# A change to a kernel

A Trainium2 kernel in raw Bass. Each change is traced through the code before it is run; then its result is given, and at the end why.

## The inputs

From the reference program:

~~~python
D_MODEL = 1024
BATCH = 1
SEQ = 512
DEPTH = 1
HEAD_DIM = 64
D_ATTN = D_MODEL // 2
D_RWKV = D_MODEL - D_ATTN
N_Q_HEADS = D_ATTN // HEAD_DIM
N_KV_HEADS = max(1, N_Q_HEADS // 4)
Q_PER_KV = N_Q_HEADS // N_KV_HEADS
D_KV = N_KV_HEADS * HEAD_DIM
WINDOW = 128
BLOCK = 128
N_BUCKETS = 32
MAX_DISTANCE = 128
N_RWKV_HEADS = D_RWKV // HEAD_DIM
LORA_DECAY = 64
LORA_ICLR = 64
LORA_GATE = 128
RWKV_COLS = 3 * D_RWKV + LORA_DECAY + LORA_ICLR + LORA_GATE
RWKV_SPLITS = (D_RWKV, 2 * D_RWKV, 3 * D_RWKV, 3 * D_RWKV + LORA_DECAY, 3 * D_RWKV + LORA_DECAY + LORA_ICLR)
D_IN = D_ATTN + 2 * D_KV + RWKV_COLS
D_FF = 4 * D_MODEL
CONV_WIDTH = 3
NORM_EPS = 1e-6
GN_EPS = 64e-5
NEG_INF = -1e30
DEPTH_2 = 2
ROT_DIM = HEAD_DIM // 4
ROPE_THETA = 500000.0
Q_BLOCK = 128
EPS = 1e-6
FOX_HEADS = D_MODEL // (2 * HEAD_DIM)
FOX_WIDTH = FOX_HEADS * HEAD_DIM
FOX_FGATE_BIAS = 3.0
DIFF_V_DIM = 2 * HEAD_DIM
DIFF_HEADS = D_MODEL // (2 * DIFF_V_DIM)
DSA_NOPE = HEAD_DIM - ROT_DIM
def setup_inputs(seed=0):
    out = dict(first_inputs(seed))
    for name, value in second_inputs(seed + 1).items():
        if name != "x":
            out[name + "_2"] = value
    return out
def setup_inputs(seed=0):
    import zlib
    import numpy as np
    out = dict(_drawn_inputs(seed))
    spreads = {}
    factors = {'norm_mix_post': 2.691,
     'norm_ffn_pre': 2.943,
     'norm_ffn_post': 3.988,
     'sinks': 4.297,
     'ln_x_g': 3.039,
     'attn_norm_2': 3.798,
     'ffn_norm_2': 4.288,
     'final_norm_2': 2.848,
     'ev_fgate_b_2': 5.496,
     'ev_lambda_q1_2': 3.653,
     'ev_lambda_k1_2': 2.684,
     'ev_subln_2': 7.25,
     'od_kv_norm_2': 8.0,
     'ffn_conv_b_2': 4.213}
    for name, (base, spread) in spreads.items():
        noise = np.random.default_rng([zlib.crc32(name.encode()), seed]).standard_normal(out[name].shape)
        drawn = base * np.exp(spread * noise) if base else spread * noise
        out[name] = __import__('jax').numpy.asarray(drawn.astype(out[name].dtype))
    for name, factor in factors.items():
        out[name] = (out[name] * factor).astype(out[name].dtype)
    return out
~~~

## The kernel

This version passes the check below. Parts that the changes do not touch are left out, as marked.

~~~python
from contextlib import ExitStack, contextmanager
import math
import numpy as np
import concourse.bass as bass
from concourse import mybir
ALU = mybir.AluOpType
ACT = mybir.ActivationFunctionType
AX = mybir.AxisListType
F32 = mybir.dt.float32
F32R = mybir.dt.float32r
P = 128
D = 1024
KD = D // P
S = 512
NT = S // P
HD = 64
NH = 8
C = 64
# ... lines 19 to 27 left out
GN_EPS = 64e-5
EHALF = math.exp(-0.5)
TURNED, BEFORE, UPTO, EYE = LEVELS, LEVELS + 1, LEVELS + 2, LEVELS + 3
CST = {}
# ... lines 32 to 47 left out
        lo, hi = CST[name]
        c[:a.shape[0], lo:hi] = a
    i = np.arange(P)
    row, col = i[:, None], i[None, :]
# ... lines 52 to 66 left out
    put("inside", np.tile(np.arange(S) % C != 0, (P, 1)))
# ... lines 68 to 86 left out
    def by(self, ins):
        ins.then_inc(self.h, 1)
        self.n += 1
        return ins
class Chain:
    def __init__(self, eng, signal, turn=None):
        self.eng, self.s, self.turn = eng, signal, turn
    def __call__(self, ins):
        self.s.by(ins)
        self.eng.wait_ge(self.s.h, self.s.n if self.turn is None else self.turn + self.s.n)
# ... lines 97 to 100 left out
def _program(nc, a, out, whole):
    names = [0]
    def sb(ctx, name, shape, dt=F32, side=None):
        names[0] += 1
        return ctx.enter_context(nc.sbuf_tensor(f"{name}_{names[0]}", shape, dt, side=side))
    here, stale, clear = [], [], []
    def sig(name, kept=False):
        names[0] += 1
        h = clear.pop() if clear and not kept else whole.enter_context(nc.semaphore(f"{name}_{names[0]}"))
        if not kept:
            here.append(h)
        return Signal(h)
    @contextmanager
    def stage(params=None):
        with nc.Block() as block:
            yield block
            old = list(stale)
            @block.gpsimd
            def _(pool):
                for h in old:
                    pool.sem_clear(h)
                if params:
                    params(pool)
        clear.extend(stale)
        stale[:] = here
        here.clear()
    banks = whole.enter_context(nc.psum_tensor("banks", [P, 8, 512], F32))
    bank = [banks[:, i, :] for i in range(8)]
# ... lines 129 to 131 left out
    ident, ones, pair = (cst[:, i * P:(i + 1) * P] for i in range(3))
    cosT, sinT = sb(whole, "cosT", [P, S]), sb(whole, "sinT", [P, S])
    NROW = 116
    pcol = sb(whole, "pcol", [P, NROW])
# ... lines 136 to 140 left out
        feed["hi"], feed["lo"] = (sb(feed["scope"], n, [P, KD, S], F32R, "right") for n in ("xhi", "xlo"))
# ... lines 142 to 144 left out
    vec, rows_of = {}, []
    at = 0
# ... lines 147 to 156 left out
        vec[name] = at
# ... lines 158 to 160 left out
    def col(name, m=0):
        return pcol[:, vec[name] + m:vec[name] + m + 1]
    RAW, CUT, AHEAD = 2, 4, 2
# ... lines 164 to 181 left out
    ORDER1 = ["K", ("q", 0), "V", ("p", 12), ("p", 13), ("q", 1), ("p", 4), ("p", 5), ("p", 6), ("q", 2),
              ("p", 7), ("p", 0), ("p", 1), ("q", 3), ("p", 2), ("p", 3), ("p", 8), ("p", 9), ("p", 10), ("p", 11)]
# ... lines 184 to 220 left out
        for dst, src in plan[s](raw[s % RAW]):
# ... lines 222 to 242 left out
    def three_passes(pe, acc, b, n, hi, lo, first, last, ready=None):
        for k in range(n):
            if ready:
                pe.wait_ge(ready.h, k + 1)
            pe.matmul(acc, whi[b][:, k, :], hi(k), start=first and k == 0, stop=False)
            pe.matmul(acc, whi[b][:, k, :], lo(k), start=False, stop=False)
            mm = pe.matmul(acc, wlo[b][:, k, :], hi(k), start=False, stop=last and k == n - 1)
        return mm
    act_chain, dve_chain = sig("act_chain", True), sig("dve_chain", True)
    def cst_dma(sp, dst, name, signal, rows_=P):
        lo, hi = CST[name]
        sp.dma_start(dst, a["cst"][0:rows_, lo:hi]).then_inc(signal.h, 16)
# ... lines 255 to 291 left out
            self.st = sb(ctx, "st", [P, 3, NT * n])
# ... lines 293 to 316 left out
        def of(self, q=0):
# ... lines 318 to 328 left out
        def root(self, act):
            pass
# ... lines 331 to 353 left out
        def root(self, act):
            act.preload_act_table_set("sqrt_and_others")
            self.first.act(act)
# ... lines 357 to 448 left out
    def project(n, dst, lead=None, side=None, post=None, before=None, begun=0):
        s0 = state["s"]
        hi, lo, rs = feed["hi"], feed["lo"], feed["rs"]
# ... lines 452 to 457 left out
            def pool_part(pool):
                u = 0
                for m in range(n):
                    split_lo(pool, s0 + m + AHEAD)
                    if m == lag and lead:
                        pool.wait_ge(lead.known.h, 1)
                    for _ in range(2 if m >= lag else 0):
                        if u <= m:
                            pool.wait_ge(free.h, u + 1)
                            scaled.by(pool.tensor_tensor(dst(u), dst(u), rs, ALU.mult))
                            u += 1
# ... lines 469 to 592 left out
    def project_out(oT, scale, mixed=None, make_side=None, gain=None):
        s0, n = state["s"], KD
        nk = KD if mixed is None else KD // 2
        to = xT if mixed is None else mixed
        free, moved, uppered, lowered, squared, summed = (sig(x) for x in ("free", "moved", "uppered", "lowered", "squared", "summed"))
        with ExitStack() as ctx:
            hi, lo = sb(ctx, "hi", [P, nk, S], F32R), sb(ctx, "lo", [P, nk, S], F32R)
            sq, acc = sb(ctx, "sq", [P, 2, S]), feed["acc"]
            lead = HeadNorm(ctx, oT, hi, lo, gain) if gain else Cut(nk, oT[:, KD - nk:KD, :], hi, lo)
            side = make_side(ctx) if make_side else Side()
            def pool_part(pool):
                for m in range(n):
                    split_lo(pool, s0 + m + AHEAD)
# ... lines 606 to 656 left out
                        dve.scalar_tensor_tensor(feed["lo"][:, m - 1, :], xT[:, m - 1, :], col(scale[0], scale[1] + m - 1),
                                                 feed["hi"][:, m - 1, :].bitcast(F32), ALU.mult, ALU.subtract).then_inc(lowered.h, 1)
# ... lines 659 to 664 left out
    def ffn(w_up, ff, w_down, conv, first, pairs, parts, func, add, acc_to, make_lead=None, tail=None):
        hi, lo, rs, acc = feed["hi"], feed["lo"], feed["rs"], feed["acc"]
# ... lines 667 to 694 left out
            def pool_part(pool):
                with pool.Fori(0, ups - 1) as i:
                    for j in range(4):
                        lo_in_loop(pool, up0 + j + AHEAD, i, KD, 4)
                w_lo.n += 4 * (ups - 1)
                for s in range(dn0 - 4 + AHEAD, dn0 + AHEAD):
                    split_lo(pool, s)
                with pool.Fori(0, dns - 1) as i:
                    for j in range(DN):
                        lo_in_loop(pool, dn0 + j + AHEAD, i, height[dn0 + j + AHEAD], DN)
                w_lo.n += DN * (dns - 1)
                for s in range(end - DN + AHEAD, end + AHEAD):
                    split_lo(pool, s)
# ... lines 708 to 882 left out
        def __init__(self, maps, w, values, out, bias=None, bar=None, paired=False, sticking=False):
            self.maps, self.w, self.values, self.out, self.bias, self.bar = maps, w, values, out, bias, bar
            self.paired, self.sticking, self.heads = paired, sticking, 1 if paired else 2
    def attend(units, lam=None):
        U = len(units)
        SETS, TURN, COPY, SUM = 2, 3, 4, 5
        scored, ready, barred, exped, inved, scanned, normed, halved, merged, flipped, ptaken, weighed, otaken = (
            sig(n) for n in ("scored", "ready", "barred", "exped", "inved", "scanned", "normed", "halved", "merged", "flipped", "ptaken",
                             "weighed", "otaken"))
# ... lines 892 to 900 left out
        with ExitStack() as ctx:
# ... lines 902 to 907 left out
            def pool_part(pool):
                for u, x in enumerate(units):
                    e, w = ex[u % 4], x.w
                    if x.sticking:
                        pool.wait_ge(scanned.h, sticks.index(u) + 1)
                        normed.by(pool.tensor_tensor(e[:, :, 0:w - 1], e[:, :, 0:w - 1], rest[u % 2][:, :, 1:w], ALU.mult))
                    elif x.paired:
                        pool.wait_ge(inved.h, softs.index(u) + 1)
                        n = pairs.index(u)
                        if n >= 2:
                            pool.wait_ge(merged.h, n - 1)
                        halved.by(pool.tensor_scalar(half[n % 2][:, 0:w], e[:, 1, 0:w], mx[u % 4][:, 2, 1:2], lam, ALU.mult, ALU.mult))
                    else:
                        pool.wait_ge(inved.h, softs.index(u) + 1)
                        for g in range(2):
                            ins = pool.tensor_scalar(e[:, g, 0:w], e[:, g, 0:w], mx[u % 4][:, 2, g:g + 1], None, ALU.mult)
                        normed.by(ins)
# ... lines 925 to 1007 left out
            def _(act):
                if pairs:
                    act.preload_act_table_set("natural_log_exp_and_others")
                for i in range(U + COPY):
# ... lines 1012 to 1018 left out
                    if i < U:
# ... lines 1020 to 1022 left out
                        if x.sticking:
                            b0, n = 2 * (i % SETS), sticks.index(i)
                            act.wait_ge(barred.h, n + 1)
                            if n >= 2:
                                act.wait_ge(scanned.h, n - 1)
                            z = banks[:, b0:b0 + 2, 0:w]
                            act.activation(sm[i % 2][:, :, 0:w], z, ACT.Sigmoid, scale=-HD ** -0.5)
                            ins = act.activation(ex[i % 4][:, :, 0:w], z, ACT.Sigmoid, scale=HD ** -0.5)
                            ready.by(ins)
                        else:
                            act.wait_ge(ready.h, i + 1)
                            for g in range(2):
# ... lines 1035 to 1142 stand in the diff
            with ExitStack() as c2:
# ... lines 1144 to 1147 left out
                ahi, alo = (sb(c2, n, [P, 4, S], F32R, "right") for n in ("ahi", "alo"))
# ... lines 1149 to 1156 stand in the diff
                    for kind in ("p", "tt", "t") if l < LEVELS - 1 else ("p", "tt"):
# ... lines 1158 to 1167 left out
                def at(q, hh):
# ... lines 1169 to 1176 left out
                    return x.rearrange("p (q h n) -> p q h n", q=2, h=4)
# ... lines 1178 to 1183 stand in the diff
                        pool.wait_ge(seeded.h, 2 * t + 1)
                        pool.tensor_tensor(four(Tt[:, t, :]), four(Tt[:, t, :]), mask(EYE), ALU.add).then_inc(seeded.h, 1)
                    for kk_ in range(4):
                        pool.wait_ge(uppered.h, kk_ + 1)
                        pool.tensor_tensor(alo[:, kk_, :], attended[:, kk_, :], ahi[:, kk_, :].bitcast(F32), ALU.subtract).then_inc(lowered.h, 1)
                    for c in range(NCH):
                        split_lo(pool, s0 + c + AHEAD)
# ... lines 1191 to 1196 left out
                def _(pe):
                    for n, (kind, t, l) in enumerate(order):
# ... lines 1199 to 1214 left out
                            wait_taken(pe, where["w", t, 0])
# ... lines 1216 to 1221 stand in the diff
                                    mm = pe.transpose(two[j][:, m * P:(m + 1) * P], src[:, m, b * P:(b + 1) * P], ident)
# ... lines 1223 to 1252 left out
                        return mm
# ... lines 1254 to 1259 stand in the diff
                        for hh in range(4):
# ... lines 1261 to 1263 left out
                        mm.then_inc(read.h, 1)
                        if c == 0 and t >= 1:
                            pe.wait_ge(otk.h, t)
# ... lines 1267 to 1301 left out
                def _(dve):
# ... lines 1303 to 1321 left out
                    for ch in range(NCH):
# ... lines 1323 to 1330 left out
                        if ch < NCH - 1:
                            dve.wait_ge(kv_.h, ch + 1)
                            chain(dve.tensor_tensor(zn[:, :, :], bank[2][:, 0:HALF].rearrange("p (a b) -> p a b", a=4), z[:, ch % 4, :, :], ALU.add))
                            dve.tensor_tensor(z[:, (ch + 1) % 4, :, :], zn[:, :, :],
                                              pc[:, :, ch:ch + 1].broadcast_to([P, 4, HD]), ALU.mult).then_inc(z_done.h, 1)
                @block.scalar
                def _(act):
                    for kk_ in range(4):
                        act.activation(ahi[:, kk_, :], attended[:, kk_, :], ACT.Copy).then_inc(uppered.h, 1)
                    for n, (kind, t, l) in enumerate(order):
                        if kind not in BY_ACT:
                            continue
                        act.wait_ge(made.h, n + 1)
# ... lines 1344 to 1349 stand in the diff
                        else:
                            ins = act.activation(four({"t": T, "y": nt, "u": u0}[kind][:, t, :]), both(pr), ACT.Copy)
                        ins.then_inc(copied.h, 1)
                    for ch in range(NCH):
# ... lines 1354 to 1356 left out
                        act.activation(f[:, ch, :], bank[3][:, :], ACT.Copy).then_inc(ftaken.h, 1)
                        if c:
                            act.wait_ge(summed.h, t + 1)
# ... lines 1360 to 1368 stand in the diff
                @block.sync
                def _(sp):
                    sp.dma_start(wgu, a["w_gate_up"][0]).then_inc(got.h, 16)
# ... lines 1372 to 1417 stand in the diff
        def __init__(self, ctx):
# ... lines 1419 to 1421 left out
        def sp(self, sp):
            for dst, w, b in [(self.c1row[:, :, :], a["conv_w"][0], a["conv_b"][0:1])] \
                    + [(self.c2row[:, l, :, :], a["ffn_conv_w_2"][l], a["ffn_conv_b_2"][l:l + 1]) for l in range(2)]:
                sp.dma_start(dst[:, 0:3, :], w.rearrange("t (m p) -> m t p", p=P)).then_inc(self.s_c.h, 16)
# ... lines 1426 to 1440 left out
        def dve_after(self, dve, chain, m):
# ... lines 1442 to 1447 left out
            if m == self.ANGLES:
# ... lines 1449 to 1457 stand in the diff
            shifted = r[:, :, :].rearrange("p a b -> p (a b)").rearrange("p (h x) -> p h x", h=NH)
            prow, sq = sb(ctx, "prow", [P, P]), sb(ctx, "sq", [P, 2, S])
            table, hot, row = sb(ctx, "table", [BUCKETS + 1, NH]), sb(ctx, "hot", [BUCKETS + 1, RLEN]), sb(ctx, "row", [NH, RLEN])
            flip, bias = sb(ctx, "flip", [P, P]), sb(ctx, "bias", [P, NH, 2 * P])
            sinks, nsinks, keepmix = sb(ctx, "sinks", [P, NH]), sb(ctx, "nsinks", [P, NH]), sb(ctx, "keepmix", [P, 14])
            qT, kd, vT, vt = sb(ctx, "qT", [P, PAIRS, S]), sb(ctx, "kd", [P, S]), sb(ctx, "vT", [P, S]), sb(ctx, "vt", [P, NT, P])
            sm = [sb(ctx, f"sm{i}", [P, 2, 2 * P + 1]) for i in range(2)]
            ex = [sb(ctx, f"ex{i}", [P, 2, 2 * P + 1]) for i in range(2)]
# ... lines 1466 to 1471 stand in the diff
            rowed, copied, packed, turned, taken, uppered, ready, squared, summed = (
                sig(x) for x in ("rowed", "copied", "packed", "turned", "taken", "uppered", "ready", "squared", "summed"))
            known, flipped_b, biased, scaled, tapped, moved = (
# ... lines 1475 to 1477 left out
            def dst(m):
                x = ORDER1[m]
                if x == "K":
                    return kd[:, :]
                if x == "V":
                    return vT[:, :]
                if x[0] == "q":
                    return qT[:, x[1], :]
                i = x[1]
                return (r, k, v)[i // 4][:, i % 4, :] if i < 12 else (zt, zg)[i - 12][:, :]
# ... lines 1488 to 1492 left out
            def unit(u):
                p, b = u // NT, u % NT
# ... lines 1495 to 1500 stand in the diff
                return 6 if u == 1 else 4
# ... lines 1502 to 1505 left out
            def pool_part(pool):
                for first, cnt, ap in rows_of[8:]:
                    pool.dma_start(prow[first:first + cnt, :], ap).then_inc(s_p.h, 16)
                def add(kk):
                    pool.wait_ge(squared.h, kk + 1)
                    if kk >= 2:
                        pool.wait_ge(summed.h, kk - 1)
                    pool.tensor_tensor(acc, acc, sq[:, kk % 2, :], ALU.add).then_inc(summed.h, 1)
                for kk in range(1, KD):
                    add(kk)
                    if kk == 3:
                        split_lo(pool, s0)
                    if kk == 5:
                        split_lo(pool, s0 + 1)
                for m in range(2, n + AHEAD):
                    split_lo(pool, s0 + m)
            block = ctx.enter_context(stage(pool_part))
            @block.sync
            def _(sp):
# ... lines 1525 to 1533 left out
                sp.dma_start(sinks[:, :], a["sinks"][0:1, :].broadcast_to([P, NH])).then_inc(s_f.h, 16)
                sp.wait_ge(s_row.h, 16)
# ... lines 1536 to 1541 stand in the diff
                pe.matmul(bank[3][0:NH, 0:RLEN], table[:, :], hot[:, :], start=True, stop=True).then_inc(rowed.h, 1)
# ... lines 1543 to 1545 left out
                pe.transpose(bank[2][:, 0:NROW], prow[0:NROW, :], ident[0:NROW, 0:NROW]).then_inc(packed.h, 1)
# ... lines 1547 to 1564 left out
                for m in range(LEAD, n):
# ... lines 1566 to 1577 stand in the diff
                        if u < 2:
# ... lines 1579 to 1616 left out
            def _(act):
# ... lines 1618 to 1623 left out
                for kk in range(KD):
                    act.wait_ge(taken.h, kk + 2)
                    act.activation(hi[:, kk, :], xT[:, kk, :], ACT.Identity, scale=col("norm_mix_pre", kk)).then_inc(uppered.h, 1)
                    if kk >= 3:
                        act.wait_ge(summed.h, kk - 2)
                    act.activation(sq[:, kk % 2, :] if kk else acc, xT[:, kk, :], ACT.Square).then_inc(squared.h, 1)
# ... lines 1630 to 1633 left out
                split_hi(act, s0 + 3)
# ... lines 1635 to 1646 stand in the diff
# ... lines 1647 to 1649 left out
                        for g in range(2):
                            ins = act.activation(ex[u % 2][:, g, c0:2 * P + 1], sm[u % 2][:, g, c0:2 * P + 1], ACT.Exp, bias=mx[u % 2][:, 0, g:g + 1],
                                                 scale=-1.0, accum_out=mx[u % 2][:, 1, g:g + 1])
# ... lines 1653 to 1656 left out
                    for u in turning(m):
# ... lines 1658 to 1661 left out
                        ptaken.by(act.activation(pt[u % 2][:, :, 0:w], bank[6][:, :].rearrange("p (g x) -> p g x", g=2)[:, :, 0:w], ACT.Copy))
                    for u in summing(m):
# ... lines 1664 to 1669 stand in the diff
                dve.wait_ge(rowed.h, 1)
                dve.tensor_scalar(row[:, :], bank[3][0:NH, 0:RLEN], HD ** 0.5, None, ALU.mult).then_inc(copied.h, 1)
                dve.wait_ge(packed.h, 1)
                dve.tensor_copy(pcol[:, :], bank[2][:, 0:NROW]).then_inc(taken.h, 1)
                for kk in range(KD + 1):
# ... lines 1675 to 1677 left out
                    if kk >= 1:
                        dve.wait_ge(taken.h, kk + 1)
                        dve.wait_ge(uppered.h, kk)
                        dve.scalar_tensor_tensor(lo[:, kk - 1, :], xT[:, kk - 1, :], col("norm_mix_pre", kk - 1), hi[:, kk - 1, :].bitcast(F32),
                                                 ALU.mult, ALU.subtract).then_inc(ready.h, 1)
# ... lines 1683 to 1694 stand in the diff
                    else:
                        moved.by(dve.tensor_tensor(dst(m), x[:, :], rs, ALU.mult))
                    for u in starting(m):
# ... lines 1698 to 1705 left out
                        for g in range(2):
                            ins = dve.tensor_tensor_reduce(sm[u % 2][:, g, c0:2 * P], bank[score_at(u) + g][:, 0:w], bias[:, p + 4 * g, c0:2 * P], -HD ** -0.5,
                                                           nsinks[:, p + 4 * g:p + 4 * g + 1], ALU.add, ALU.min, mx[u % 2][:, 0, g:g + 1])
                        masked.by(ins)
                    if mixed(m):
                        i = ORDER1[m][1]
                        dve.wait_ge(tapped.h, mixed_before[m] + 1)
                        moved.by(dve.scalar_tensor_tensor(dst(m)[:, 1:S], x[:, 0:S - 1], col("mix", i), dst(m)[:, 1:S], ALU.mult, ALU.add))
                    for u in starting(m):
# ... lines 1715 to 1717 left out
                        chain(dve.reciprocal(mx[u % 2][:, 2, :], mx[u % 2][:, 1, :]))
# ... lines 1719 to 1724 stand in the diff
        def __init__(self, ctx, af, av, bv, rotated, vta, vtb, forget, mask, lam, lam_init, cosT, sinT):
# ... lines 1726 to 1854 left out
            self.sq = sb(ctx, "sq", [P, S])
# ... lines 1856 to 1951 left out
            sq_, sk_, sv_ = (sb(ctx, n, [P, 4, S]) for n in ("sq", "sk", "sv"))
# ... lines 1953 to 2058 left out
    def layer_one():
        open_feed()
        with ExitStack() as st:
            oT = sb(st, "oT", [P, KD, S])
# ... lines 2063 to 2072 stand in the diff
    def layers():
# ... lines 2074 to 2078 left out
        for layer in range(2):
            with ExitStack() as at:
                oT = sb(at, "oT", [P, KD, S])
# ... lines 2082 to 2108 left out
~~~

## The check

Each version is built for the chip and then run in the instruction-level simulator with its race detector on. The run must end, and the outputs must be finite and agree with the reference within bounds. A version can fail by a data race, a semaphore race, a deadlock, NaN or inf, wrong values, a read of memory that it has not written, or a refusal by the build. The simulator fills memory that was never written with NaN and refuses most reads of bytes that still belong to an earlier tile. The race detector takes semaphore waits and drains, with what follows from them, as order. Queue order serves between TensorE's matmuls and transposes, except in the row-tile case below; on another engine it does not order a compute instruction's write after an earlier compute instruction's read, whatever the distance. It also counts as data races, when nothing orders them, two engines on one PSUM bank and 32-partition quadrant, reads included; two matmuls from different row tiles of one tiling mode into one bank and quadrant; and two Pool instructions in which different Q7 cores both read or both write the same 16 partitions, the cores being counted from each operand's start partition. A wait on an engine's compute instruction covers its earlier compute instructions. Most reads of SBUF or PSUM bytes last written under another tensor's name are refused, padding included.

## Change 1, to the kernel above

~~~diff
--- before.py
+++ after.py
@@ -1035,108 +1035,47 @@
                                 ins = act.activation(ex[i % 4][:, g, 0:w], sm[i % 2][:, g, 0:w], ACT.Exp, bias=mx[i % 4][:, 0, g:g + 1], scale=-1.0,
                                                      accum_out=mx[i % 4][:, 1, g:g + 1])
                             exped.by(ins)
-    def rwkv(r, k, v, zt, zg, oT, attended, f):
+    def rwkv(r, k, v, zg, aa, kk, decay, oT, attended, f):
         with ExitStack() as ctx:
-            cs, aa, ep, em, kk, tmp = (sb(ctx, n, [P, 4, S]) for n in ("cs", "aa", "ep", "em", "kk", "tmp"))
+            cs, ep, em, vt = (sb(ctx, n, [P, 4, S]) for n in ("cs", "ep", "em", "vt"))
             masks = sb(ctx, "masks", [P, 10, C])
             pc = sb(ctx, "pc", [P, 4, NCH])
             with ExitStack() as c1:
-                inside = sb(c1, "inside", [P, S])
-                lora = sb(c1, "lora", [P, S])
-                s_in, pre, sg1, sg2, scan, expd, sq, sm_, mxd, rtd, inverted, spread, pr, bsum = (
-                    sig(n) for n in ("s_in", "pre", "sg1", "sg2", "scan", "expd", "sq", "summed", "bounded", "rooted", "inverted", "spread", "pr", "bsum"))
-                st = sb(c1, "st", [P, 3, NT * NH])
-                decayed = sig("decayed")
-                def pool_part(pool):
-                    pool.wait_ge(expd.h, 8)
-                    pool.wait_ge(pr.h, 4)
-                    pool.tensor_tensor(r[:, :, :], r[:, :, :], ep[:, :, :], ALU.mult).then_inc(decayed.h, 1)
-                block = c1.enter_context(stage(pool_part))
+                s_in, expd, pr, bsum = (sig(n) for n in ("s_in", "expd", "pr", "bsum"))
+                block = c1.enter_context(stage())
+                def ends(m):
+                    return ep[:, m, :].rearrange("p (c t) -> p c t", t=C)
                 @block.sync
                 def _(sp):
-                    sp.dma_start(lora[0:HD, :], a["w_decay_up"][0]).then_inc(s_in.h, 16)
-                    sp.dma_start(lora[HD:P, :], a["w_iclr_up"][0]).then_inc(s_in.h, 16)
                     cst_dma(sp, masks[:, :, :].rearrange("p l n -> p (l n)"), "packed", s_in)
-                    cst_dma(sp, inside[:, :], "inside", s_in)
+                    sp.wait_ge(s_in.h, 16)
                 @block.scalar
                 def _(act):
-                    act.activation(zt[0:HD, :], zt[0:HD, :], ACT.Tanh).then_inc(sg1.h, 1)
+                    for m in range(4):
+                        act.activation(ep[:, m, :], decay[:, m, :], ACT.Exp, scale=-EHALF).then_inc(expd.h, 1)
+                        act.activation(em[:, m, :], decay[:, m, :], ACT.Exp, scale=EHALF).then_inc(expd.h, 1)
+                    for m in range(4):
+                        act.wait_ge(expd.h, 2 * m + 1)
+                        act.activation(pc[:, m, :], ends(m)[:, :, C - 1], ACT.Copy)
                     act.activation(zg[:, :], zg[:, :], ACT.Sigmoid)
-                    for m in range(8):
-                        act.wait_ge(pre.h, m + 1)
-                        dst, b = (cs, "w0") if m < 4 else (aa, "a0")
-                        act.activation(dst[:, m % 4, :], bank[m][:, :], ACT.Sigmoid, bias=col(b, m % 4)).then_inc(sg2.h, 1)
-                    act.wait_ge(mxd.h, 1)
-                    act.activation(st[:, 1, :], st[:, 0, :], ACT.Sqrt).then_inc(rtd.h, 1)
-                    for m in range(4):
-                        act.wait_ge(scan.h, m + 1)
-                        act.activation(ep[:, m, :], tmp[:, m, :], ACT.Exp, scale=-EHALF).then_inc(expd.h, 1)
-                        act.activation(em[:, m, :], tmp[:, m, :], ACT.Exp, scale=EHALF).then_inc(expd.h, 1)
                 @block.tensor
                 def _(pe):
-                    pe.wait_ge(s_in.h, 16 * 4)
-                    pe.wait_ge(sg1.h, 1)
-                    for m in range(8):
-                        lo_, hi_ = (0, HD) if m < 4 else (HD, P)
-                        pe.matmul(bank[m][:, :], lora[lo_:hi_, (m % 4) * P:(m % 4 + 1) * P], zt[lo_:hi_, :],
-                                  start=True, stop=True).then_inc(pre.h, 1)
-                    for m in range(4):
-                        pe.wait_ge(sq.h, m + 1)
-                        pe.wait_ge(sg2.h, 4)
-                        for t in range(NT):
-                            mm = pe.matmul(bank[t][:, 2 * m:2 * m + 2], cs[:, m, t * P:(t + 1) * P], pair[:, 0:P:HD], start=True, stop=True)
-                    mm.then_inc(sm_.h, 1)
-                    pe.wait_ge(inverted.h, 1)
-                    for m in range(4):
-                        for t in range(NT):
-                            for q in range(2):
-                                x = t * NH + 2 * m + q
-                                mm = pe.matmul(bank[m][q * HD:(q + 1) * HD, t * P:(t + 1) * P], st[:, 2, x:x + 1].broadcast_to([P, HD]), ident,
-                                               start=True, stop=True)
-                        mm.then_inc(spread.h, 1)
                     for m in range(4):
                         pe.wait_ge(pr.h, m + 1)
-                        pe.wait_ge(sg2.h, 4 + m + 1)
                         pe.matmul(bank[4 + m][:, :], pair, cs[:, m, :], start=True, stop=True).then_inc(bsum.h, 1)
                 @block.vector
                 def _(dve):
-                    chain = Chain(dve, dve_chain)
-                    dve.wait_ge(s_in.h, 16 * 4)
                     for m in range(4):
-                        chain(dve.tensor_scalar(kk[:, m, :], k[:, m, :], col("k_k", m), None, ALU.mult))
-                    for m in range(4):
-                        dve.wait_ge(sg2.h, m + 1)
-                        scan.by(dve.tensor_tensor_scan(tmp[:, m, :], inside[:, :], cs[:, m, :], 0.0, ALU.mult, ALU.add))
-                    dve.wait_ge(scan.h, 4)
-                    for m in range(4):
-                        sq.by(dve.tensor_tensor(cs[:, m, :], kk[:, m, :], kk[:, m, :], ALU.mult))
-                    dve.wait_ge(sm_.h, 1)
-                    mxd.by(dve.tensor_scalar(st[:, 0, :].rearrange("p (t h) -> p t h", t=NT), banks[:, 0:4, 0:NH], 1e-24, None, ALU.max))
-                    dve.wait_ge(rtd.h, 1)
-                    dve.reciprocal(st[:, 2, :], st[:, 1, :]).then_inc(inverted.h, 1)
-                    for m in range(4):
-                        dve.wait_ge(sg2.h, 4 + m + 1)
-                        chain(dve.tensor_scalar(cs[:, m, :], aa[:, m, :], -1.0, col("k_a", m), ALU.add, ALU.mult))
-                        chain(dve.scalar_tensor_tensor(k[:, m, :], cs[:, m, :], 1.0, k[:, m, :], ALU.add, ALU.mult))
                         pr.by(dve.scalar_tensor_tensor(cs[:, m, :], r[:, m, :], col("r_k", m), k[:, m, :], ALU.mult, ALU.mult))
                     for m in range(4):
-                        dve.wait_ge(spread.h, m + 1)
-                        chain(dve.scalar_tensor_tensor(kk[:, m, :], kk[:, m, :], -1.0, bank[m][:, :], ALU.mult, ALU.mult))
-                    dve.wait_ge(expd.h, 8)
-                    for m in range(4):
-                        ins = dve.scalar_tensor_tensor(aa[:, m, :], aa[:, m, :], -1.0, kk[:, m, :], ALU.mult, ALU.mult)
-                    chain(ins)
-                    dve.tensor_tensor(k[:, :, :], k[:, :, :], em[:, :, :], ALU.mult)
-                    chain(dve.tensor_tensor(aa[:, :, :], aa[:, :, :], em[:, :, :], ALU.mult))
-                    for m in range(4):
                         kc = kk[:, m, :].rearrange("p (c t) -> p c t", t=C)
-                        ec = ep[:, m, :].rearrange("p (c t) -> p c t", t=C)
-                        chain(dve.tensor_tensor(kc[:, :, 1:C], kc[:, :, 1:C], ec[:, :, 0:C - 1], ALU.mult))
-                        chain(dve.tensor_copy(pc[:, m, :], ec[:, :, C - 1]))
+                        dve.wait_ge(expd.h, 2 * m + 2)
+                        dve.tensor_tensor(kc[:, :, 1:C], kc[:, :, 1:C], ends(m)[:, :, 0:C - 1], ALU.mult)
+                        dve.tensor_tensor(aa[:, m, :], aa[:, m, :], em[:, m, :], ALU.mult)
                     for m in range(4):
                         dve.wait_ge(bsum.h, m + 1)
-                        chain(dve.tensor_tensor(cs[:, m, :], bank[4 + m][:, :], v[:, m, :], ALU.mult))
-            vt, kt, bt, at_ = tmp, ep, em, v
+                        dve.tensor_tensor(cs[:, m, :], bank[4 + m][:, :], v[:, m, :], ALU.mult)
+            kt, bt, at_ = ep, em, v
             u0, nt = v, oT
             wt = kk[:, :, :].rearrange("p t (c h n) -> p t c h n", c=2, h=4)
             HALF = 4 * HD
@@ -1149,8 +1088,8 @@
                 s0 = state["s"]
                 made, took, copied, seeded, uppered, lowered = (
                     sig(n) for n in ("made", "took", "copied", "seeded", "uppered", "lowered"))
-                read, u_done, kv_, z_done, produced, rtook, summed, otk, ftaken = (
-                    sig(n) for n in ("read", "u_done", "kv", "z_done", "produced", "rtook", "summed", "otk", "ftaken"))
+                read, u_done, kv_, z_done, produced, rtook, summed, otk, ftaken, decayed = (
+                    sig(n) for n in ("read", "u_done", "kv", "z_done", "produced", "rtook", "summed", "otk", "ftaken", "decayed"))
                 order = [(kind, t, 0) for kind in ("nt", "p0") for t in range(NT)]
                 order += [("turn", x, 0) for x in range(8)]
                 for l in range(1, LEVELS):
@@ -1178,6 +1117,8 @@
                 def both(pr):
                     return banks[:, 2 * pr:2 * pr + 2, 0:HALF].rearrange("p q (h n) -> p q h n", h=4)
                 def pool_part(pool):
+                    pool.tensor_tensor(k[:, :, :], k[:, :, :], em[:, :, :], ALU.mult).then_inc(decayed.h, 1)
+                    pool.tensor_tensor(r[:, :, :], r[:, :, :], ep[:, :, :], ALU.mult).then_inc(decayed.h, 1)
                     for t in range(NT):
                         wait_taken(pool, where["nt", t, 0])
                         pool.tensor_tensor(four(Tt[:, t, :]), four(nt[:, t, :]), mask(TURNED), ALU.mult).then_inc(seeded.h, 1)
@@ -1216,6 +1157,8 @@
                         two = bank[2 * (n % 4)], bank[2 * (n % 4) + 1]
                         if kind == "turn":
                             src = (v, k, aa, kk)[t // 2]
+                            if t == 2:
+                                pe.wait_ge(decayed.h, 1)
                             for j in range(2):
                                 b = t % 2 * 2 + j
                                 for m in range(4):
@@ -1254,6 +1197,7 @@
                     for n in range(len(order) - 4, len(order)):
                         wait_taken(pe, n)
                     pe.wait_ge(lowered.h, 4)
+                    pe.wait_ge(decayed.h, 2)
                     for ch in range(NCH):
                         t, c = ch // 2, ch % 2
                         pe.wait_ge(z_done.h, ch + 1)
@@ -1344,6 +1288,8 @@
                         pr = n % 4
                         if kind == "turn":
                             b = t % 2 * 2
+                            if t == 2:
+                                act.wait_ge(decayed.h, 2)
                             ins = act.activation((vt, kt, bt, at_)[t // 2][:, b:b + 2, :], banks[:, 2 * pr:2 * pr + 2, :], ACT.Copy)
                         elif kind == "w":
                             ins = act.activation(wt[:, t, :, :, :], both(pr), ACT.Copy)
@@ -1360,9 +1306,9 @@
                             act.activation(oT[:, :, t * P:(t + 1) * P].rearrange("p a (c j) -> p c a j", c=2), both(3), ACT.Copy).then_inc(otk.h, 1)
                 state["s"] += NCH
             with ExitStack() as c5:
-                gm, gd, g1, g2, g3, g4, rooted, inverted, spread, got = (
-                    sig(n) for n in ("mean", "centred", "squared", "summed", "meaned", "gate", "rooted", "inverted", "spread", "got"))
-                st = sb(c5, "st", [P, 3, NT * NH])
+                meaned, centred, squared, summed, rooted, gated, got, set_ = (
+                    sig(n) for n in ("meaned", "centred", "squared", "summed", "rooted", "gated", "got", "set"))
+                eps = sb(c5, "eps", [P, 1])
                 wgu = u0[:, 0, :]
                 dd, sqd = kk, aa
                 block = c5.enter_context(stage())
@@ -1372,46 +1318,37 @@
                 @block.tensor
                 def _(pe):
                     for m in range(4):
-                        pe.matmul(bank[m][:, :], pair, oT[:, m, :], start=True, stop=True).then_inc(gm.h, 1)
+                        pe.matmul(bank[m][:, :], pair, oT[:, m, :], start=True, stop=True).then_inc(meaned.h, 1)
                     for m in range(4):
-                        pe.wait_ge(g1.h, m + 1)
-                        for t in range(NT):
-                            mm = pe.matmul(bank[4 + t][:, 2 * m:2 * m + 2], sqd[:, m, t * P:(t + 1) * P], pair[:, 0:P:HD], start=True, stop=True)
-                    mm.then_inc(g2.h, 1)
+                        pe.wait_ge(squared.h, m + 1)
+                        pe.matmul(bank[4 + m][:, :], pair, sqd[:, m, :], start=True, stop=True).then_inc(summed.h, 1)
                     pe.wait_ge(got.h, 16)
                     for m in range(4):
-                        pe.matmul(bank[m][:, :], wgu[:, m * P:(m + 1) * P], zg[:, :], start=True, stop=True).then_inc(g4.h, 1)
-                    pe.wait_ge(inverted.h, 1)
-                    for m in range(4):
-                        for t in range(NT):
-                            for q in range(2):
-                                x = t * NH + 2 * m + q
-                                mm = pe.matmul(bank[4 + m][q * HD:(q + 1) * HD, t * P:(t + 1) * P], st[:, 2, x:x + 1].broadcast_to([P, HD]), ident,
-                                               start=True, stop=True)
-                        mm.then_inc(spread.h, 1)
+                        pe.matmul(bank[m][:, :], wgu[:, m * P:(m + 1) * P], zg[:, :], start=True, stop=True).then_inc(gated.h, 1)
                 @block.scalar
                 def _(act):
+                    chain = Chain(act, act_chain)
+                    act.preload_act_table_set("natural_log_exp_and_others")
                     for m in range(4):
-                        act.wait_ge(gd.h, m + 1)
-                        act.activation(sqd[:, m, :], dd[:, m, :], ACT.Square).then_inc(g1.h, 1)
-                    act.wait_ge(g3.h, 1)
-                    act.activation(st[:, 1, :], st[:, 0, :], ACT.Sqrt).then_inc(rooted.h, 1)
+                        act.wait_ge(centred.h, m + 1)
+                        act.activation(sqd[:, m, :], dd[:, m, :], ACT.Square).then_inc(squared.h, 1)
+                    act.wait_ge(set_.h, 1)
+                    for m in range(4):
+                        act.wait_ge(summed.h, m + 1)
+                        chain(act.activation(sqd[:, m, :], bank[4 + m][:, :], ACT.Ln, scale=1.0 / HD, bias=eps[:, :]))
+                        act.activation(sqd[:, m, :], sqd[:, m, :], ACT.Exp, scale=-0.5).then_inc(rooted.h, 1)
                 @block.vector
                 def _(dve):
                     chain = Chain(dve, dve_chain)
+                    dve.memset(eps[:, :], GN_EPS).then_inc(set_.h, 1)
                     for m in range(4):
-                        dve.wait_ge(gm.h, m + 1)
-                        dve.scalar_tensor_tensor(dd[:, m, :], bank[m][:, :], -1.0 / HD, oT[:, m, :], ALU.mult, ALU.add).then_inc(gd.h, 1)
-                    dve.wait_ge(g2.h, 1)
-                    dve.tensor_scalar(st[:, 0, :].rearrange("p (t h) -> p t h", t=NT), banks[:, 4:8, 0:NH], 1.0 / HD, GN_EPS, ALU.mult, ALU.add)\
-                       .then_inc(g3.h, 1)
-                    dve.wait_ge(rooted.h, 1)
-                    dve.reciprocal(st[:, 2, :], st[:, 1, :]).then_inc(inverted.h, 1)
+                        dve.wait_ge(meaned.h, m + 1)
+                        dve.scalar_tensor_tensor(dd[:, m, :], bank[m][:, :], -1.0 / HD, oT[:, m, :], ALU.mult, ALU.add).then_inc(centred.h, 1)
                     for m in range(4):
-                        dve.wait_ge(spread.h, m + 1)
-                        chain(dve.scalar_tensor_tensor(dd[:, m, :], dd[:, m, :], col("ln_g", m), bank[4 + m][:, :], ALU.mult, ALU.mult))
+                        dve.wait_ge(rooted.h, m + 1)
+                        chain(dve.scalar_tensor_tensor(dd[:, m, :], dd[:, m, :], col("ln_g", m), sqd[:, m, :], ALU.mult, ALU.mult))
                         chain(dve.scalar_tensor_tensor(dd[:, m, :], dd[:, m, :], col("ln_b", m), cs[:, m, :], ALU.add, ALU.add))
-                        dve.wait_ge(g4.h, m + 1)
+                        dve.wait_ge(gated.h, m + 1)
                         chain(dve.tensor_tensor(oT[:, m, :], dd[:, m, :], bank[m][:, :], ALU.mult))
     class TableSide(Side):
         CONV, ANGLES = 1, 3
@@ -1449,9 +1386,9 @@
                 self.tables.dve(dve, chain)
             if m == self.ANGLES + 3:
                 self.tables.last_dve(dve, chain)
-    def first_stage(oT, r, k, v, zt, zg):
+    def first_stage(oT, r, k, v, zt, zg, aa, unit_k, decay):
         s0, n, LEAD = state["s"], len(ORDER1), 2
-        UNITS, PAIRS = 4 * NT, 4
+        UNITS, PAIRS, TURNS = 4 * NT, 4, 3
         hi, lo, rs, acc = feed["hi"], feed["lo"], feed["rs"], feed["acc"]
         with ExitStack() as ctx:
             xin = oT.rearrange("p k s -> p (k s)").rearrange("p (t d) -> p t d", t=NT)
@@ -1466,6 +1403,11 @@
             pt = [sb(ctx, f"pt{i}", [P, 2, 2 * P]) for i in range(2)]
             mx = [sb(ctx, f"mx{i}", [P, 3, 2]) for i in range(2)]
             rstd = Rstd(ctx, 1, D, EPS, 3)
+            lora, inside, rated = cosT, sinT, vT
+            halved, mixin, roots = sb(ctx, "halved", [P, 8]), sb(ctx, "mixin", [P, S]), sb(ctx, "roots", [P, S])
+            roots = [roots, mixin]
+            s_l, tanhed, ranked, ratesof, scanned, keyed, ksquared, ksummed, bounded, rooted = (
+                sig(x) for x in ("s_l", "tanhed", "ranked", "rates", "scanned", "keyed", "ksquared", "ksummed", "bounded", "rooted"))
             s_p = sig("s_p", True)
             s_x = [sig("s_x0"), sig("s_x1")]
             s_cst, s_q, s_t, s_f, s_row = (sig(x) for x in ("s_cst", "s_q", "s_t", "s_f", "s_row"))
@@ -1495,6 +1437,13 @@
                 lo_, hi_ = max(b - 1, 0) * P, (b + 1) * P
                 return p, b, lo_, hi_, hi_ - lo_
             FIRST = 3
+            AT_Z = ORDER1.index(("p", 12))
+            AT_K = [ORDER1.index(("p", 4 + i)) for i in range(4)]
+            RANK, MIX, KSQUARE, KSUM = 6, 8, 13, 16
+            def low_rank(m):
+                return divmod(m - RANK, 2) if RANK <= m < RANK + 8 else (None, None)
+            def key_of(m, at):
+                return m - at if at <= m < at + 4 else None
             def starting(m):
                 return [0, 1] if m == FIRST else [m - 2] if FIRST < m <= UNITS + 1 else []
             def score_at(u):
@@ -1536,6 +1485,10 @@
                 sp.dma_start(shifted, bass.AP(tensor=scratch.tensor, offset=0, ap=[[1, P], [RLEN, NH], [1, 2 * P]])).then_inc(s_row.h, 16)
                 for m in range(RAW, n + LOADED):
                     load(sp, s0 + m)
+                    if m == RAW + 2:
+                        sp.dma_start(lora[0:HD, :], a["w_decay_up"][0]).then_inc(s_l.h, 16)
+                        sp.dma_start(lora[HD:P, :], a["w_iclr_up"][0]).then_inc(s_l.h, 16)
+                        cst_dma(sp, inside[:, :], "inside", s_l)
             @block.tensor
             def _(pe):
                 pe.wait_ge(s_t.h, 48)
@@ -1566,12 +1519,31 @@
                     pe.wait_ge(w_lo.h, s0 + m + 1)
                     if m == 3:
                         pe.wait_ge(known.h, 1)
-                    if m >= 4:
-                        pe.wait_ge(moved.h, m - 3)
-                    three_passes(pe, bank[m % 4][:, :], (s0 + m) % CUT, KD, lambda kk: hi[:, kk, :], lambda kk: lo[:, kk, :], True, True)\
+                    if m >= TURNS:
+                        pe.wait_ge(moved.h, m - TURNS + 1)
+                    three_passes(pe, bank[m % TURNS][:, :], (s0 + m) % CUT, KD, lambda kk: hi[:, kk, :], lambda kk: lo[:, kk, :], True, True)\
                         .then_inc(w_used.h, 1)
                     if m == 2:
                         rstd.pe(pe)
+                    i, h = low_rank(m)
+                    if i is not None:
+                        if m == RANK:
+                            pe.wait_ge(s_l.h, 48)
+                            pe.wait_ge(tanhed.h, 1)
+                        else:
+                            pe.wait_ge(ratesof.h, m - RANK)
+                        for q in range(2):
+                            mm = pe.matmul(bank[3][:, q * 2 * P:(q + 1) * 2 * P], lora[q * HD:(q + 1) * HD, i * P:(i + 1) * P],
+                                           zt[q * HD:(q + 1) * HD, h * 2 * P:(h + 1) * 2 * P], start=True, stop=True)
+                        mm.then_inc(ranked.h, 1)
+                    i = key_of(m, KSUM)
+                    if i is not None:
+                        pe.wait_ge(ksquared.h, i + 1)
+                        if i == 0:
+                            pe.wait_ge(ratesof.h, 8)
+                        else:
+                            pe.wait_ge(bounded.h, i)
+                        pe.matmul(bank[3][:, :], pair, sq[:, i % 2, :], start=True, stop=True).then_inc(ksummed.h, 1)
                     for u in starting(m):
                         p, b, lo_, hi_, w = unit(u)
                         pe.wait_ge(moved.h, at_q[p] + 1)
@@ -1635,12 +1607,19 @@
                 for q in range(4):
                     act.wait_ge(flipped_b.h, q + 1)
                     biased.by(act.activation(bias[:, 2 * q:2 * q + 2, :].rearrange("p h x -> p (h x)"), bank[4 + q][:, :], ACT.Copy))
+                chain = Chain(act, act_chain)
+                act.preload_act_table_set("exp_and_others")
+                act.wait_ge(known.h, 1)
+                def root(i):
+                    act.wait_ge(bounded.h, i + 1)
+                    chain(act.activation(roots[i % 2][:, :], roots[i % 2][:, :], ACT.Ln))
+                    act.activation(roots[i % 2][:, :], roots[i % 2][:, :], ACT.Exp, scale=-0.5).then_inc(rooted.h, 1)
                 for m in range(n):
                     if m >= 2:
                         split_hi(act, s0 + m + AHEAD)
                     if mixed(m):
                         act.wait_ge(scaled.h, mixed_before[m] + 1)
-                        tapped.by(act.activation(dst(m), bank[m % 4][:, :], ACT.Identity, scale=keepmix[:, ORDER1[m][1]:ORDER1[m][1] + 1]))
+                        tapped.by(act.activation(dst(m), bank[m % TURNS][:, :], ACT.Identity, scale=keepmix[:, ORDER1[m][1]:ORDER1[m][1] + 1]))
                     for u in starting(m):
                         w = unit(u)[4]
                         c0 = 2 * P - w
@@ -1664,6 +1643,35 @@
                         p, b = unit(u)[:2]
                         act.wait_ge(weighed.h, u + 1)
                         otaken.by(act.activation(oT[:, p, b * P:(b + 1) * P], bank[7][:, u % 4 * P:(u % 4 + 1) * P], ACT.Copy))
+                    if m == AT_Z + 1:
+                        act.wait_ge(moved.h, AT_Z + 1)
+                        act.activation(zt[0:HD, :], zt[0:HD, :], ACT.Tanh).then_inc(tanhed.h, 1)
+                    if m - 1 in AT_K:
+                        i = AT_K.index(m - 1)
+                        act.wait_ge(moved.h, m)
+                        act.activation(unit_k[:, i, :], k[:, i, :], ACT.Identity, scale=col("k_k", i)).then_inc(keyed.h, 1)
+                    i, h = low_rank(m)
+                    if i is not None:
+                        act.wait_ge(ranked.h, m - RANK + 1)
+                        if h == 0 and i >= 1:
+                            act.wait_ge(scanned.h, i)
+                        c = slice(h * 2 * P, (h + 1) * 2 * P)
+                        act.activation(rated[:, c], bank[3][:, 0:2 * P], ACT.Tanh, scale=0.5, bias=halved[:, i:i + 1])
+                        act.activation(aa[:, i, c], bank[3][:, 2 * P:4 * P], ACT.Tanh, scale=0.5, bias=halved[:, 4 + i:5 + i]).then_inc(ratesof.h, 1)
+                    i = key_of(m, KSQUARE)
+                    if i is not None:
+                        act.wait_ge(keyed.h, i + 1)
+                        if i == 0:
+                            act.wait_ge(summed.h, KD - 1)
+                        if i >= 2:
+                            act.wait_ge(ksummed.h, i - 1)
+                        act.activation(sq[:, i % 2, :], unit_k[:, i, :], ACT.Square).then_inc(ksquared.h, 1)
+                    if m == UNITS + 1:
+                        act.preload_act_table_set("natural_log_exp_and_others")
+                    i = key_of(m, KSUM + 1)
+                    if i is not None:
+                        root(i)
+                root(3)
             @block.vector
             def _(dve):
                 chain = Chain(dve, dve_chain)
@@ -1683,12 +1691,17 @@
                 dve.tensor_scalar(keepmix[:, :], pcol[:, vec["mix"]:vec["mix"] + 14], -1.0, 1.0, ALU.mult, ALU.add)
                 dve.wait_ge(s_f.h, 32)
                 chain(dve.tensor_scalar(nsinks[:, :], sinks[:, :], -1.0, None, ALU.mult))
+                chain(dve.tensor_scalar(halved[:, :], pcol[:, vec["w0"]:vec["w0"] + 8], 0.5, None, ALU.mult))
                 rstd.dve(dve)
                 dve.wait_ge(rstd.spread.h, 1)
                 dve.tensor_copy(rs, rstd.of()).then_inc(known.h, 1)
                 dve.wait_ge(known.h, 1)
+                def unit_key(i):
+                    dve.wait_ge(rooted.h, i + 1)
+                    chain(dve.scalar_tensor_tensor(unit_k[:, i, :], unit_k[:, i, :], -1.0, roots[i % 2][:, :], ALU.mult, ALU.mult))
+                    chain(dve.scalar_tensor_tensor(aa[:, i, :], aa[:, i, :], -1.0, unit_k[:, i, :], ALU.mult, ALU.mult))
                 for m in range(n):
-                    x = bank[m % 4]
+                    x = bank[m % TURNS]
                     dve.wait_ge(w_used.h, s0 + m + 1)
                     if mixed(m):
                         scaled.by(dve.tensor_tensor(x[:, :], x[:, :], rs, ALU.mult))
@@ -1719,6 +1732,25 @@
                         for g in range(2):
                             ins = dve.tensor_scalar(ex[u % 2][:, g, c0:2 * P], ex[u % 2][:, g, c0:2 * P], mx[u % 2][:, 2, g:g + 1], None, ALU.mult)
                         normed.by(ins)
+                    if MIX <= m < MIX + 8 and (m - MIX) % 2 == 0:
+                        i = (m - MIX) // 2
+                        if i == 0:
+                            dve.wait_ge(s_l.h, 48)
+                        dve.wait_ge(ratesof.h, 2 * i + 2)
+                        chain(dve.tensor_scalar(rated[:, :], rated[:, :], 0.5, 0.5, ALU.mult, ALU.add))
+                        scanned.by(dve.tensor_tensor_scan(decay[:, i, :], inside[:, :], rated[:, :], 0.0, ALU.mult, ALU.add))
+                        chain(dve.tensor_scalar(aa[:, i, :], aa[:, i, :], 0.5, 0.5, ALU.mult, ALU.add))
+                        chain(dve.tensor_scalar(mixin[:, :], aa[:, i, :], -1.0, col("k_a", i), ALU.add, ALU.mult))
+                        dve.wait_ge(keyed.h, i + 1)
+                        chain(dve.scalar_tensor_tensor(k[:, i, :], mixin[:, :], 1.0, k[:, i, :], ALU.add, ALU.mult))
+                    i = key_of(m, KSUM)
+                    if i is not None:
+                        dve.wait_ge(ksummed.h, i + 1)
+                        bounded.by(dve.tensor_scalar(roots[i % 2][:, :], bank[3][:, :], 1e-24, None, ALU.max))
+                    i = key_of(m, KSUM + 1)
+                    if i is not None:
+                        unit_key(i)
+                unit_key(3)
         state["s"] += n
     class EvenSide(Side):
         OPENS, PICKS, TURNS_A, TURNS_B = 6, 7, 11, 17
@@ -2063,10 +2095,12 @@
             with ExitStack() as rw:
                 r, k, v = (sb(rw, n, [P, 4, S]) for n in "rkv")
                 zt, zg = sb(rw, "zt", [P, S]), sb(rw, "zg", [P, S])
-                first_stage(oT, r, k, v, zt, zg)
+                aa, kk = sb(rw, "aa", [P, 4, S]), sb(rw, "kk", [P, 4, S])
+                decay = oT[:, 4:8, :]
+                first_stage(oT, r, k, v, zt, zg, aa, kk, decay)
                 close_feed()
                 f = sb(held, "f", [P, KD, S], F32, "right")
-                rwkv(r, k, v, zt, zg, oT[:, 4:8, :], oT[:, 0:4, :], f)
+                rwkv(r, k, v, zg, aa, kk, decay, oT[:, 4:8, :], oT[:, 0:4, :], f)
             open_feed()
             project_out(oT, None, f, TableSide)
         return f
~~~

### Trace

1. Hunks in diff order.
 - `rwkv` signature and first block: `lora`, `inside`, `st`, the norms and the pool part go. `ep`, `em` come from `decay`, `pc` is written by ScalarE, `kk`, `aa`, `cs` by VectorE, with banks 4 to 7 and semaphores `s_in`, `expd`, `pr`, `bsum`.
 - Second block: the k and r decays move to Pool, with a new `decayed` semaphore and waits in PE and ScalarE.
 - Last block: sums go to banks 4 to 7 in full width, with Ln/Exp on ScalarE, `eps` and renamed semaphores.
 - `first_stage`: arguments `aa, unit_k, decay`; TURNS = 3, which frees bank 3; aliases `lora = cosT`, `inside = sinT`, `rated = vT`; new `halved`, `mixin`, `roots` and ten semaphores; low rank at m = 6..13, mixing at m = 8, 10, 12, 14, squares at 13..16, sums at 16..19.
 - `layer_one`: `aa`, `kk` allocated earlier; `decay = oT[:, 4:8, :]`.

2. First block of `rwkv`. ScalarE issues eight Exps, then waits `2 * m + 1` on `expd` before copying `ends(m)` into `pc`; for m = 3 that is 7, the increment of `ep[:, 3, :]`. VectorE waits `2 * m + 2` before it touches `kk` and `aa`, so both Exps of that m are done. `cs` is rewritten after `bsum` m + 1, and that matmul read `cs[:, m, :]` after `pr` m + 1. The product reads bank 4 + m after the same `bsum`. The mask DMA is waited for by `sp.wait_ge(s_in.h, 16)`. Closed.

3. Second block. Could PE transpose k before Pool has scaled it? `(v, k, aa, kk)[t // 2]` is k at t = 2, 3, and `pe.wait_ge(decayed.h, 1)` stands at t == 2. ScalarE overwrites `ep` (as `kt`) from t = 2 and `em` (as `bt`) from t = 4, while Pool reads both. `act.wait_ge(decayed.h, 2)` at t == 2 covers both reads. The two Pool multiplies lead its part with no wait, so they cannot be held up. r is guarded by `pe.wait_ge(decayed.h, 2)` ahead of the chunk loop. The operands of `nt` and `p0` are in lines left out.

4. Last block. Gate matmuls overwrite banks 0 to 3. PE has then waited `squared` 4, which follows `centred` 4 and so VectorE's reads of those banks. Ln writes `sqd[:, m, :]` after `summed` m + 1, past PE's read of it; the chain separates Ln from Exp. `eps` is written before `set_`. VectorE reads `sqd` after `rooted` m + 1, which also covers the Square reads of `dd`. Closed.

5. Bank turns in `first_stage`. m = 3 goes to bank 0 after `moved` 1, m = 10 to bank 1 after `moved` 8 (m = 7 moved), and m = 19 to bank 1 after `moved` 17 (m = 16 moved). Bank 3 serves the row product and `Rstd`; PE waits `known` at m == 3, so the first low-rank matmul at m = 6 follows the copy to `rs`. Closed.

6. The low-rank matmuls. At m = 6, `divmod(0, 2)` gives i = 0, h = 0. PE waits `s_l` 48 (three DMAs of 16) and `tanhed` 1, then runs:
 q = 0: `bank[3][:, 0:256]`, `lora[0:64, 0:128]`, `zt[0:64, 0:256]`;
 q = 1: `bank[3][:, 256:512]`, `lora[64:128, 0:128]`, `zt[64:128, 0:256]`.
 Both have a 64-row contraction. One starts at partition 0 and the other at partition 64. Per the Trainium skill's tensor engine page, the row part of the tile position comes from where the operands start in SBUF, so these are two row tiles of one tiling mode.
 Does anything order them? The loop body holds only the matmul; `mm.then_inc(ranked.h, 1)` follows both, and the wait on `ratesof` stands before both. Are the banks different? No: both outputs lie in the 2 KiB of bank 3, over all 128 partitions and so all four quadrants. Disjoint columns do not help. The Trainium skill's PSUM page says that different row tiles may not access one bank at the same time, that software must order them, and that a measured pair into one bank and quadrant raises the collision error. Queue order does not serve across row tiles of one tiling mode in one bank and quadrant. The old code sent the halves to `bank[m]` with m < 4 and m >= 4, which are different banks. This is a data race at m = 6, repeated through m = 13 (i = 3, h = 1).

7. Bank 3 across engines. At m = 7 PE waits `ratesof` 1, after ScalarE's two reads; at m = 13 it waits 7. The first key sum waits `ratesof` 8 and later ones `bounded` i, VectorE's read. Closed.

8. Aliases. `rated` is rewritten at h == 0, i >= 1 only after `scanned` i; VectorE's in-place halving precedes that scan by a chain. `decay` shares bytes with `xin`, whose transposes precede the `w_used` values VectorE has waited for by m = 8. `sq` is reused after `summed` 7. `roots[1]` is `mixin`, last read at m = 14 under a chain and written again at m = 17. The vT transposes are in lines left out.

9. Progress. ScalarE at m = 8 waits `scanned` 1, which VectorE gives in its m = 8 after `ratesof` 2 and `keyed` 1, both from ScalarE's m = 7. ScalarE at m = 16 waits `ksummed` 2, from PE's m = 17. PE there needs `bounded` 1 from VectorE's m = 16, whose `tapped` wait is met earlier in ScalarE's m = 16. No cycle appears in the printed lines.

10. Space. `aa` and `kk` add 16 KiB per partition during `first_stage`, and `mixin` and `roots` 4 KiB more. The total cannot be formed with weight and raw buffers left out, so a refusal remains only a possibility.

11. Weighing. The q = 0 and q = 1 pair in bank 3 is unordered on every schedule and is met at m = 6, before the later `rwkv` blocks. The remaining printed handshakes close. A build refusal over space would come earlier but has no support in the printed lines. The expected failure is a data race between two row tiles in one PSUM bank.

Verdict before the run: it fails with a data race (chance of passing: 6 in 100).

### Result

The version failed with a data race.

~~~text
PsumBankConflict: PSUM bank conflict (core 0): PE WRITE(banks) and the earlier PE WRITE(banks) both use PSUM bank 3, partitions 0-31, and nothing orders them: the earlier instruction is PE instruction #243 and engine PE is only synchronized with PE instructions through #214. PSUM collision: two Tensor Engine matmuls from different row tiles (stationary operands at SBUF partitions 0 and 64, tiling mode 64x128) write the same PSUM bank quadrant (partitions 0-127 and 0-127) without ordering. The PE array runs different row tiles of one tiling mode concurrently; on trn2 this is NRT error 1004 (PSUM_COLLISION) at 4 or more fp32 columns per matmul and silently wrong sums at 1-2 columns.
Prior Instruction I-422 :  PE Matmult wait:S[tanhed_70]>=1 out=[dt.float32@banks_set+1536:[[4096, 128], [1, 256]]] in=[dt.float32@zt_34_set:[[512, 64], [1, 256]], dt.float32@cosT_3_set:[[512, 64], [1, 128]]] start_tensor_calc=True stop_tensor_calc=True tile_size=(64, 128) tile_position=(0, 0) 
Current Instruction I-423 :  PE Matmult out=[dt.float32@banks_set+1792:[[4096, 128], [1, 256]]] in=[dt.float32@zt_34_set+32768:[[512, 64], [1, 256]], dt.float32@cosT_3_set+32768:[[512, 64], [1, 128]]] start_tensor_calc=True stop_tensor_calc=True tile_size=(64, 128) tile_position=(64, 0)  update:S[ranked_71]++1
~~~

## Trying a fix

Step 6 of the trace found this fault. PE #243 (I-422) and I-423 are the q = 0 and q = 1 matmuls from `lora` (`cosT_3`), tile positions (0, 0) and (64, 0), columns 0 and 256 of bank 3. A completion wait between them must supply order; no spare bank is printed.

~~~diff
--- before.py
+++ after.py
@@ -1534,7 +1534,8 @@
                             pe.wait_ge(ratesof.h, m - RANK)
                         for q in range(2):
-                            mm = pe.matmul(bank[3][:, q * 2 * P:(q + 1) * 2 * P], lora[q * HD:(q + 1) * HD, i * P:(i + 1) * P],
-                                           zt[q * HD:(q + 1) * HD, h * 2 * P:(h + 1) * 2 * P], start=True, stop=True)
-                        mm.then_inc(ranked.h, 1)
+                            if q:
+                                pe.wait_ge(ranked.h, 2 * (m - RANK) + 1)
+                            pe.matmul(bank[3][:, q * 2 * P:(q + 1) * 2 * P], lora[q * HD:(q + 1) * HD, i * P:(i + 1) * P],
+                                      zt[q * HD:(q + 1) * HD, h * 2 * P:(h + 1) * 2 * P], start=True, stop=True).then_inc(ranked.h, 1)
                     i = key_of(m, KSUM)
                     if i is not None:
@@ -1653,5 +1654,5 @@
                     i, h = low_rank(m)
                     if i is not None:
-                        act.wait_ge(ranked.h, m - RANK + 1)
+                        act.wait_ge(ranked.h, 2 * (m - RANK) + 2)
                         if h == 0 and i >= 1:
                             act.wait_ge(scanned.h, i)
~~~

PE now waits for count 2 * (m - RANK) + 1 before the second half, so the two row tiles cannot meet in bank 3. ScalarE waits for 2 through 16, always both halves; the next pair already waits for `ratesof`. No semaphore or memory is added, and PE waits only for a matmul it has already issued. The build got past allocation, so the main risk is a later fault in the `rwkv` blocks or the left-out lines that this race hid. Chance of passing: 68 in 100.

The patched version passed the check.

The pass confirms that the patch cures the race in simulation; the patched version was not run on a chip. The added order is the missing one, and it gives up the overlap of the two halves. "A completion wait between them must supply order" is too strong: operands zero-padded to one 128-row contraction would leave a single row tile.

## Why change 1 failed

The Trainium skill's PSUM page gives the rule that decides the case: different row tiles may not access one PSUM bank at the same time, and software must order them. Before the change the halves had banks of their own, 0 to 3 and 4 to 7, so the lines needed no wait. A chip would be harmed: the page measured error 1004 for such a pair at 4 or more fp32 columns, and each matmul here has 256.

The trace in hindsight. The trace's forecast was right, and step 6 decided it. Step 9 is wrong in one point: `scanned` 1 does not need `keyed` 1, since `dve.wait_ge(keyed.h, i + 1)` stands after the scan; its finding of no cycle is unharmed. Step 1 is loose in saying that the k and r decays move to Pool: r's multiply and a `decayed` semaphore were already in the Pool part of the first block, and only k's came from VectorE. Step 3 left the operands of `nt` and `p0` open, step 8 the vT transposes, and step 10 the space total, all for left-out lines. The patched version's pass settles these for the simulator and the build, as the patch leaves those parts alone.

To carry over. When a change sends two matmuls from different row tiles of one tiling mode, such as contractions of 64 rows that start at SBUF partitions 0 and 64, into one PSUM bank and 32-partition quadrant, check that a completion wait or an explicit drain, or what follows from one, orders them; disjoint columns and queue order do not separate such row tiles.
